# A change to a kernel

A Trainium2 kernel in raw Bass. Each change is traced through the code before it is run; then its result is given, and at the end why.

## The inputs

From the reference program:

~~~python
D_MODEL = 1024
BATCH = 1
SEQ = 256
DEPTH = 2
N_MEM = 256
HEAD_DIM = 64
EPS = 1e-6
MASK_VALUE = -1e9
LB_FLOOR = 1e-30
FOX_W = D_MODEL // 4
FOX_H = FOX_W // HEAD_DIM
FOX_BLOCK = 128
HG_W = D_MODEL // 4
HG_H = HG_W // HEAD_DIM
HG_K = HEAD_DIM
HG_V = HEAD_DIM
HG_CHUNK = 64
M2_W = D_MODEL // 2
M2_P = HEAD_DIM
M2_H = M2_W // M2_P
M2_G = 2
M2_N = 128
M2_CONV = 4
M2_CHUNK = 128
M2_CONV_CH = M2_W + 2 * M2_G * M2_N
D_MIX = FOX_W + HG_W + M2_W
IN_SPLITS = (FOX_W, FOX_W, FOX_W, FOX_H, HG_W, HG_W, HG_W, HG_W, M2_W, M2_CONV_CH, M2_H)
D_IN = 3 * FOX_W + FOX_H + 4 * HG_W + M2_W + M2_CONV_CH + M2_H
XA_H = 4
XA_D = D_MODEL // XA_H
D_FF = 128 * ((8 * D_MODEL // 3 + 127) // 128)
N_EXPERTS = 8
TOP_K = 2
MOE_BLOCK = 128
N_DENSE = (DEPTH + 1) // 2
N_MOE = DEPTH // 2
kernel_name = 'hybrid_fox_hgrn2_ssd_moe_trunk'
~~~

The reference program's inputs, by name, type and shape:

~~~text
x: float32 [1, 256, 1024]
mem: float32 [1, 256, 1024]
mix_norm_w: float32 [2, 1024]
w_in: float32 [2, 1024, 3340]
fox_f_bias: float32 [2, 4]
fox_norm_w: float32 [2, 256]
hg_lb_raw: float32 [2, 256]
hg_norm_w: float32 [2, 256]
m2_conv_w: float32 [2, 4, 1024]
m2_conv_b: float32 [2, 1024]
m2_dt_bias: float32 [2, 8]
m2_a_log: float32 [2, 8]
m2_d: float32 [2, 8]
m2_norm_w: float32 [2, 512]
w_out: float32 [2, 1024, 1024]
xa_norm_w: float32 [2, 1024]
xa_mem_norm_w: float32 [2, 1024]
xa_w_q: float32 [2, 1024, 1024]
xa_w_kv: float32 [2, 1024, 2048]
xa_w_o: float32 [2, 1024, 1024]
ffn_norm_w: float32 [2, 1024]
ffn_w1: float32 [1, 1024, 5632]
ffn_w2: float32 [1, 2816, 1024]
moe_router: float32 [1, 1024, 8]
moe_w1: float32 [1, 8, 1024, 5632]
moe_w2: float32 [1, 8, 2816, 1024]
final_norm_w: float32 [1024]
~~~

## The kernel

This version passes the check below. Parts that the changes do not touch are left out, as marked.

~~~python
from contextlib import ExitStack
import numpy as np
import concourse.bass as bass
from concourse import mybir
ALU = mybir.AluOpType
ACT = mybir.ActivationFunctionType
F32 = mybir.dt.float32
F32R = mybir.dt.float32r
U32 = mybir.dt.uint32
AX = mybir.AxisListType
P = 128
D = 1024
S = 256
NT = S // P
KT = D // P
DEPTH = 2
DFF = 2816
NF = DFF // P
NE = 8
# ... lines 20 to 24 left out
LEVELS = (1, 2, 4, 8, 16, 32, 64)
CW = 2048
RING = 4
XRING = 6
HRING = 3
PASSES = 2
# ... lines 31 to 34 left out
FFN_CHUNKS = W1_CHUNKS + W2_CHUNKS
# ... lines 36 to 71 left out
    for half in LEVELS:
        same = (r[:, None] // (2 * half)) == (r[None, :] // (2 * half))
        masks.append(same & ((r[:, None] // half) % 2 == 0) & ((r[None, :] // half) % 2 == 1))
    return np.stack(masks, axis=1).astype(np.uint32).reshape(P, -1)
def build(nc, x, mem, par, con, lvl, lin_w, ffn_w, out):
    groups = []
    for layer in range(DEPTH):
# ... lines 79 to 84 left out
    def evac_count(g):
        return sum(by_dve(q) == by_dve(g) for q in groups[:GI[g] + 1] if q[0] != "w1")
    def chunk0(layer, name=None):
        base = layer * (LIN_CHUNKS + FFN_CHUNKS)
        return base + (LIN_CHUNKS if name is None else 2 * PIDX[name])
    MOE0 = chunk0(1)
    with ExitStack() as ctx:
        def sb(name, shape, dt=F32):
            return ctx.enter_context(nc.sbuf_tensor(name, shape, dt))[:]
        def sem(name):
            return ctx.enter_context(nc.semaphore(name))
# ... lines 96 to 98 left out
        def over(name, at, n):
            return nc.alloc_sbuf_tensor_at(name, [P, n], F32R, offset=arena_at + 4 * at)[:]
# ... lines 101 to 103 left out
        whi = sb("whi", [P, HRING, CW], F32R)
        h = sb("h", [P, NT, D])
        xn = sb("xn", [P, NT, D])
        xTh, xTl = sb("xTh", [P, KT, S], F32R), sb("xTl", [P, KT, S], F32R)
        mTh, mTl = sb("mTh", [P, KT * S], F32R), sb("mTl", [P, KT * S], F32R)
        memTh, memTl = (m.rearrange("p (k s) -> p k s", k=KT) for m in (mTh, mTl))
        xgh, xgl = (m.rearrange("p (e k s) -> p e k s", e=2, k=KT) for m in (mTh, mTl))
# ... lines 111 to 123 left out
        def carve(at, *shape):
            n = int(np.prod(shape))
            assert at + n <= ARENA, at + n
            v = arena[:, at:at + n]
            if len(shape) == 1:
                return v
            names = "abcd"[:len(shape)]
            return v.rearrange(f"p ({' '.join(names)}) -> p {' '.join(names)}",
                               **{c: s for c, s in zip(names[1:], shape[1:])})
        def const(name):
            return consts[:, CCOL[name][0]:CCOL[name][1]]
        def par_(name, layer=None):
            a, b = PCOL[name if layer is None else (name, layer)]
            return params[:, a:b]
# ... lines 138 to 170 left out
        qX = carve(0, KT, S)
        Px = carve(2048, 4 * NT, S)
        PTx = carve(11264, 4, 2, S)
        hTh, hTl = (over(name, at, NF * S).rearrange("p (f s) -> p f s", f=NF)
# ... lines 175 to 187 stand in the diff
        raw12 = small_(NT * 12).rearrange("p (t c) -> p t c", c=12)
        X12, AX12, EX12, Z12, ZZ12, PO12, SP12, A12 = (
            small_(NT * 12).rearrange("p (t c) -> p t c", c=12) for _ in range(8))
# ... lines 191 to 201 left out
        lg = small_(NT * NE).rearrange("p (t e) -> p t e", e=NE)
        top8 = small_(NT * 8).rearrange("p (t e) -> p t e", e=8)
        idx8 = small_(NT * 8).rearrange("p (t e) -> p t e", e=8)
        idxf = small_(NT * 8).rearrange("p (t e) -> p t e", e=8)
        gd = small_(NT)
        ge = small_(NT)
        gs = small_(NT)
        g12 = small_(2 * NT).rearrange("p (k t) -> p k t", k=2)
        oh = small_(NT * NE).rearrange("p (t e) -> p t e", e=NE)
        routed = small_(NT * NE).rearrange("p (t e) -> p t e", e=NE)
        gates = small_(NT * (NE + 1)).rearrange("p (t e) -> p t e", e=NE + 1)
        pos = small_(PASSES * NT * (NE + 1)).rearrange("p (r t e) -> p r t e", r=PASSES, t=NT)
        most = small_(1)
        over_flag = small_(1)
        pb = ctx.enter_context(nc.psum_tensor("pb", [P, 8, 512], F32))[:]
        slot_loaded = [sem(f"slot_loaded{i}") for i in range(RING)]
        hi_ready = sem("hi_ready")
        lo_ready = sem("lo_ready")
        w_used = sem("w_used")
# ... lines 221 to 235 left out
        lin_dve = sem("lin_dve")
        dve_c = sem("dve_c")
# ... lines 238 to 279 left out
        silu_ready = sem("silu_ready")
        g_ready = sem("g_ready")
        hT_hi = sem("hT_hi")
# ... lines 283 to 288 stand in the diff
        x_loaded = [sem(f"x_loaded{i}") for i in range(XRING)]
        sel_ready = sem("sel_ready")
        gathered = sem("gathered")
        xg_hi = sem("xg_hi")
        xg_lo = sem("xg_lo")
        hid_turned = sem("hid_turned")
        y_hi = sem("y_hi")
# ... lines 296 to 300 left out
        rt_lg = sem("rt_lg")
        rt_d = sem("rt_d")
        rt_e = sem("rt_e")
        fin_ready = sem("fin_ready")
        def moe_chunk(p):
            return MOE0 + p * NE * FFN_CHUNKS
        def projected(eng, name, layer):
            eng.wait_ge(w_used, chunk0(layer, name) + 2)
# ... lines 309 to 314 left out
        def _(sp):
# ... lines 316 to 318 left out
            def load(n, src):
                if n >= RING:
                    sp.wait_ge(w_used, n - RING + 1)
# ... lines 322 to 330 left out
            sp.wait_ge(w_used, chunk0(1, "xo0") + 1)
            def load_experts(p):
                with sp.Fori(0, NE // 2) as pair:
                    for e in range(2):
                        for c in range(FFN_CHUNKS):
                            m = e * FFN_CHUNKS + c
                            sp.wait_ge(w_used, pair * (2 * FFN_CHUNKS) + (moe_chunk(p) + m - XRING + 1))
                            sp.dma_start(xraw_slots[m % XRING], ffn_w[1 + pair * 2 + e, c]
                                         ).then_inc(x_loaded[m % XRING], 16)
            load_experts(0)
            sp.wait_ge(routed_ok, 1)
# ... lines 342 to 345 left out
            sp.dma_start(out.rearrange("b (t p) d -> p (b t) d", p=P), xn[:, :, :]).then_inc(out_sent, 16)
# ... lines 347 to 360 left out
        def _(act):
            split, squares = [0], [0]
            def split_to(n):
                while split[0] <= min(n, MOE0 - 1):
                    m = split[0]
                    act.wait_ge(slot_loaded[m % RING], 16 * (m // RING + 1))
                    if m >= HRING:
                        act.wait_ge(w_used, m - HRING + 1)
                    nc.scalar.activation(whi[:, m % HRING, :], raw[:, m % RING, :], ACT.Copy).then_inc(hi_ready, 1)
# ... lines 370 to 372 left out
            def mean_square(src, by_dve=True):
# ... lines 374 to 376 left out
                nc.scalar.activation(sq[:, 1, :], src[:, 1, :], ACT.Square, scale=D ** -0.5,
                                     accum_out=ssq[:, 1:2]).then_inc(sq_act, 1)
            act.wait_ge(x_in, 16)
            mean_square(h, False)
            act.wait_ge(lbx_ready, 1)
# ... lines 382 to 387 stand in the diff
                    for i in range(2):
                        k = 2 * b + i
                        ins = nc.scalar.activation(dst[:, k, :], pb[:, 4 + b, i * S:(i + 1) * S], ACT.Copy,
                                                   scale=w[:, k:k + 1])
                    ins.then_inc(xT_hi, 1)
            def take(name, layer, *ops):
                after(name, layer)
                projected(act, name, layer)
                b = bank(name, layer)
                for dst, a, z, func, scale, one in ops:
# ... lines 398 to 403 stand in the diff
                return ap.rearrange("p (b a) s -> p b (a s)", b=2)
            for layer in range(DEPTH):
# ... lines 406 to 409 left out
                turn_out(norm_no(layer, "mix"), xTh, par_("mix_w", layer))
# ... lines 411 to 419 left out
                nc.scalar.activation(EX12, AX12, ACT.Exp, scale=-1.0).then_inc(e12_ready, 1)
                nc.scalar.activation(hr, cols(hfT), ACT.Exp, scale=-1.0).then_inc(hg_e, 1)
# ... lines 422 to 458 left out
                nc.scalar.activation(xs, pb[:, 6:8, :], ACT.Copy).then_inc(m2_xs, 1)
# ... lines 460 to 486 left out
                nc.scalar.activation(PTx[:, 0:2, :, :].rearrange("p h m s -> p h (m s)"), pb[:, 4:6, :],
                                     ACT.Copy).then_inc(xa_pta, 1)
                for i in range(2):
                    act.wait_ge(xa_o, 2 * layer + i + 1)
# ... lines 491 to 496 stand in the diff
                    for j in range(NF // 2):
                        split_to(chunk0(0) + 2 * j + 1 + HRING)
                        act.wait_ge(w_used, chunk0(0) + 2 * j + 2)
                        b = 2 * (j % 2)
                        nc.scalar.activation(silu[:, j % 2, :, :], pb[:, b:b + 2, 0:S], ACT.Silu).then_inc(silu_ready, 1)
                        act.wait_ge(g_ready, j + 1)
# ... lines 503 to 526 stand in the diff
                                         ACT.Copy).then_inc(y_hi, 1)
                def selection_turned(expert):
                    act.wait_ge(selT_psum, expert + 1)
                    nc.scalar.activation(selT, pb[:, 6, 0:S], ACT.Copy).then_inc(selT_ready, 1)
                def two_experts(pair, last):
                    for e in range(2):
                        expert = pair * 2 + (e + p * NE)
                        lag = pair * 2 + (e + p * (NE + 1))
                        done = [HRING]
                        def split_experts(m):
                            while done[0] <= m and not (last and e * FFN_CHUNKS + done[0] >= 2 * FFN_CHUNKS):
                                c = e * FFN_CHUNKS + done[0]
                                at = pair * (2 * FFN_CHUNKS) + (moe_chunk(p) + c)
                                act.wait_ge(x_loaded[c % XRING], pair * (2 * FFN_CHUNKS // XRING * 16) + 16 * (
                                    c // XRING + 1 + p * NE * FFN_CHUNKS // XRING))
                                act.wait_ge(w_used, at - HRING + 1)
                                nc.scalar.activation(whi[:, (MOE0 + c) % HRING, :], xraw_slots[c % XRING],
                                                     ACT.Copy).then_inc(hi_ready, 1)
                                done[0] += 1
                        outputs_hi(expert)
                        for j in range(NF // 2):
                            split_experts(2 * j + 1 + HRING)
                            act.wait_ge(w_used, expert * FFN_CHUNKS + (MOE0 + 2 * j + 2))
                            nc.scalar.activation(xsilu[:, j % 2, :], pb[:, j % 2, 0:S], ACT.Silu).then_inc(silu_ready, 1)
                            if j >= 1:
                                hidden_hi(act, j - 1, expert)
                            if j == 1:
                                selection_turned(lag)
                            if j == 8:
                                gathered_hi(lag + 1, 1 - e)
                        split_experts(W1_CHUNKS + HRING)
                        hidden_hi(act, NF // 2 - 1, expert)
                        split_experts(FFN_CHUNKS - 1 + HRING)
                gathered_hi(p * (NE + 1), 0)
                with act.Fori(0, NE // 2 - 1) as pair:
                    two_experts(pair, False)
                two_experts(NE // 2 - 1, True)
                outputs_hi((p + 1) * NE)
                selection_turned(p * (NE + 1) + NE)
            def hidden_hi(eng, j, expert):
                eng.wait_ge(hid_turned, expert * (NF // 2) + (j + 1))
                nc.scalar.activation(hTh[:, 2 * j:2 * j + 2, 0:P],
                                     pb[:, 4 + j % 2, 0:2 * P].rearrange("p (f s) -> p f s", f=2),
                                     ACT.Copy).then_inc(hT_hi, 1)
            experts(0)
# ... lines 572 to 578 stand in the diff
        def _(pe):
            ident = const("ident")
            upto, after, before, ones = const("upto"), const("after"), const("before"), const("ones")
            ones_after = consts[:, CCOL["ones"][0]:CCOL["ones"][0] + 2 * P]
# ... lines 583 to 593 left out
            def split_product(o, lhs, rhs, first, last):
                (lh, ll), (rh, rl) = lhs, rhs
                nc.tensor.matmul(o, lh, rh, start=first, stop=False)
                nc.tensor.matmul(o, lh, rl, start=False, stop=False)
                return nc.tensor.matmul(o, ll, rh, start=False, stop=last)
            def parts(n):
                return whi[:, n % HRING, :], wlo[:, n % RING, :]
            def columns_ready(layer, what, k):
                pe.wait_ge(xT_lo, 4 * norm_no(layer, what) + k // 2 + 1)
            def project(name, layer, act_in, chunks=(0, 1), norm=None):
                g = GI[name, layer]
                prev = groups[g - 2]
                if 0 in chunks and g >= 2 and prev[0] != "w1":
                    pe.wait_ge(lin_dve if by_dve(prev) else lin_act, evac_count(prev))
                b = bank(name, layer)
                for c in chunks:
                    n = chunk0(layer, name) + c
                    pe.wait_ge(lo_ready, n + 1)
# ... lines 612 to 629 left out
                    mm.then_inc(w_used, 1)
            X, M = (xTh, xTl), (memTh, memTl)
            for layer in range(DEPTH):
# ... lines 633 to 638 left out
                pe.wait_ge(lin_act, evac_count(("fq_fk", layer)))
# ... lines 640 to 701 left out
                for hd in range(HG_H):
                    v = vtok[:, :, 256 + hd * DH:256 + (hd + 1) * DH]
                    at = 4 * (hd % 2) + 2 * (hd // 2)
# ... lines 705 to 751 left out
                pe.wait_ge(lin_act, evac_count(("xq1", layer)))
# ... lines 753 to 783 left out
                if layer == 0:
                    pe.wait_ge(lin_dve, evac_count(("xo1", 0)))
                    for j in range(NF // 2):
# ... lines 787 to 789 left out
                        for i in range(2):
                            n = chunk0(0) + 2 * j + i
                            pe.wait_ge(lo_ready, n + 1)
# ... lines 793 to 800 left out
                            mm.then_inc(w_used, 1)
                    for c in range(W2_CHUNKS):
                        n = chunk0(0) + W1_CHUNKS + c
                        pe.wait_ge(hT_lo, c + 1)
                        pe.wait_ge(lo_ready, n + 1)
                        w = [part.rearrange("p (k m) -> p k m", k=2) for part in parts(n)]
                        for k in range(2):
                            f = 2 * c + k
                            for t in range(NT):
                                for half in range(2):
                                    mm = split_product(pb[:, 4 + 2 * t + half, :],
                                                       [part[:, f, t * P:(t + 1) * P] for part in (hTh, hTl)],
                                                       [part[:, k, half * 512:(half + 1) * 512] for part in w],
# ... lines 814 to 833 stand in the diff
                    pe.wait_ge(sel_ready, count + 1)
                    for k in range(KT):
                        for t in range(NT):
                            for i, part in enumerate((xnh, xnl)):
# ... lines 838 to 844 stand in the diff
                    mm.then_inc(selT_psum, 1)
                def spread_outputs(count, t):
                    if t == 0:
                        pe.wait_ge(selT_ready, count + 1)
                        pe.wait_ge(y_lo, count + 1)
                    else:
                        pe.wait_ge(ffn_added, count * 2 + 2)
# ... lines 852 to 857 left out
                pe.wait_ge(xn_lo, 1)
                gather(p * (NE + 1), 0)
                with pe.Fori(0, NE // 2) as pair:
                    for e in range(2):
                        expert = pair * 2 + (e + p * NE)
                        lag = pair * 2 + (e + p * (NE + 1))
                        def turn_hidden(j):
                            pe.wait_ge(g_ready, expert * (NF // 2) + (NF // 2 + j + 1))
# ... lines 866 to 868 left out
                            mm.then_inc(hid_turned, 1)
                        def ready(c):
# ... lines 871 to 880 stand in the diff
                                    mm = split_product(pb[:, j % 2, :], [part[:, e, k, :] for part in (xgh, xgl)],
                                                       [part[:, kk, :] for part in w], k == 0, k == KT - 1)
                                mm.then_inc(w_used, 1)
                            if j >= 1:
                                if j >= 3:
                                    pe.wait_ge(hT_lo, expert * (NF // 2) + (NF // 2 + j - 2))
# ... lines 887 to 893 left out
                            if j == 8:
                                pe.wait_ge(ffn_added, lag * 2 + 3)
                                gather(lag + 1, 1 - e)
                        for c in range(W2_CHUNKS):
                            w = [part.rearrange("p (k m) -> p k m", k=2) for part in ready(W1_CHUNKS + c)]
                            if c == 0:
                                pe.wait_ge(y_lo, lag + 1)
                            pe.wait_ge(hT_lo, expert * (NF // 2) + (NF // 2 + c + 1))
                            for k in range(2):
                                f = 2 * c + k
                                for half in range(2):
                                    mm = split_product(pb[:, 2 + half, :], [part[:, f, 0:P] for part in (hTh, hTl)],
                                                       [part[:, k, half * 512:(half + 1) * 512] for part in w],
                                                       f == 0, f == NF - 1)
                            mm.then_inc(w_used, 1)
                            if c == 0:
# ... lines 910 to 916 stand in the diff
            experts(0)
            pe.wait_ge(routed_ok, 1)
            more = pe.value_load(over_flag[0:1, :].bitcast(U32), min_val=0, max_val=1)
# ... lines 920 to 923 left out
        def _(dve):
            chain, split = [0], [0]
            V = nc.vector
            def link(ins):
                chain[0] += 1
                ins.then_inc(dve_c, 1)
                dve.wait_ge(dve_c, chain[0])
            def split_to(n):
                while split[0] <= min(n, MOE0 - 1):
                    m = split[0]
                    dve.wait_ge(hi_ready, m + 1)
                    V.tensor_tensor(wlo[:, m % RING, :], raw[:, m % RING, :], whi[:, m % HRING, :].bitcast(F32),
                                    ALU.subtract).then_inc(lo_ready, 1)
# ... lines 937 to 943 left out
            def rstd_of(src):
# ... lines 945 to 948 left out
                V.tensor_scalar(ssq[:, 0:NT], ssq[:, 0:NT], EPS, None, ALU.add).then_inc(ss_ready, 1)
# ... lines 950 to 955 left out
            def turn_out(no, hi, lo, w):
                for b in range(4):
                    dve.wait_ge(xT_hi, 4 * no + b + 1)
                    for i in range(2):
                        k = 2 * b + i
                        ins = V.scalar_tensor_tensor(out=lo[:, k, :], in0=pb[:, 4 + b, i * S:(i + 1) * S],
                                                     scalar=w[:, k:k + 1], in1=hi[:, k, :].bitcast(F32),
                                                     op0=ALU.mult, op1=ALU.subtract)
# ... lines 964 to 969 stand in the diff
                for t in (1, 0):
                    hh = h[:, t, half * 512:(half + 1) * 512]
                    V.tensor_tensor(hh, hh, pb[:, b + t, :], ALU.add).then_inc(lin_dve if t == 0 else (
                        rows_ready if half else half0_added), 1)
# ... lines 974 to 982 left out
            link(V.tensor_tensor(lb_s, lbe[:, 0:2], lbe[:, 2:4], ALU.add))
            link(V.reciprocal(lb_s, lb_s))
            for l in range(DEPTH):
                ins = V.tensor_tensor(lbe[:, 2 * l:2 * l + 2], lbe[:, 2 * l:2 * l + 2], lb_s, ALU.mult)
            link(ins)
            V.tensor_tensor(lb[:, 0:2], lbe[:, 0:2], lbe[:, 0:2], ALU.subtract)
            link(V.tensor_tensor(lb[:, 2:4], lbe[:, 0:2], lbe[:, 2:4], ALU.add))
# ... lines 990 to 995 stand in the diff
                else:
                    normalise(h)
                turn_out(norm_no(layer, "mix"), xTh, xTl, par_("mix_w", layer))
# ... lines 999 to 1003 left out
                dve.wait_ge(lin_act, evac_count(("gate_small", layer)))
# ... lines 1005 to 1012 left out
                def convolve(half):
                    after(f"xbc{half}", layer)
                    dve.wait_ge(lin_act, evac_count((f"xbc{half}", layer)))
# ... lines 1016 to 1073 left out
                V.tensor_reduce(nmax[:, 4:8], pb[:, 4:8, P:3 * P], AX.X, ALU.max, negate=True).then_inc(fox_max, 1)
# ... lines 1075 to 1090 left out
                def exponents(lv):
# ... lines 1092 to 1094 left out
                    if lv < NL - 1:
                        half = LEVELS[lv - 1]
# ... lines 1097 to 1149 left out
                    ins = V.tensor_tensor(ALm[:, t, :, :], const("after").unsqueeze(1).to_broadcast([P, M2_H, P]),
                                          bc(A12[:, t, 4:12], P), ALU.mult)
                ins.then_inc(m2_a, 1)
                dve.wait_ge(hg_o, layer + 1)
                V.tensor_copy(xn[:, :, 256:512], pb[:, 7, :].rearrange("p (t c) -> p t c", t=NT)).then_inc(hg_ok, 1)
# ... lines 1155 to 1185 left out
                V.tensor_scalar(ss[:, :, 8:10], ss[:, :, 8:10], 1.0 / 256, EPS, ALU.mult, ALU.add).then_inc(ss_ready, 1)
# ... lines 1187 to 1195 left out
                V.tensor_tensor(xn[:, :, 256:512], xn[:, :, 256:512], gate, ALU.mult).then_inc(xn_ready, 1)
# ... lines 1197 to 1202 left out
                dve.wait_ge(lin_dve, evac_count(("out1", layer)))
# ... lines 1204 to 1221 left out
                for i in range(2):
                    dve.wait_ge(xa_oh, 2 * layer + i + 1)
                    V.tensor_tensor(xTl[:, 4 * i:4 * i + 4, :].rearrange("p (b a) s -> p b (a s)", a=2),
                                    pb[:, 4 + 2 * i:6 + 2 * i, :],
                                    xTh[:, 4 * i:4 * i + 4, :].rearrange("p (b a) s -> p b (a s)", a=2).bitcast(F32),
                                    ALU.subtract).then_inc(xa_ol, 1)
# ... lines 1228 to 1233 stand in the diff
                after("xo1", layer)
                turn_out(norm_no(layer, "ffn"), xTh, xTl, par_("ffn_w", layer))
                if layer == 0:
                    for j in range(NF // 2):
# ... lines 1238 to 1244 left out
                        V.tensor_tensor(hTl[:, 2 * j:2 * j + 2, :], gated[:, j % 2, :, :],
                                        hTh[:, 2 * j:2 * j + 2, :].bitcast(F32), ALU.subtract).then_inc(hT_lo, 1)
                    split_to(chunk0(0) + FFN_CHUNKS - 2 + HRING)
                    dve.wait_ge(w_used, chunk0(0) + FFN_CHUNKS)
                    for t in (1, 0):
                        hh = h[:, t, :].rearrange("p (n c) -> p n c", c=512)
                        V.tensor_tensor(hh, hh, pb[:, 4 + 2 * t:6 + 2 * t, :],
# ... lines 1252 to 1312 stand in the diff
                                    yh.rearrange("p (a c) -> p a c", a=2).bitcast(F32),
                                    ALU.subtract).then_inc(y_lo, 1)
                def add_outputs(count, col, t):
                    dve.wait_ge(spread, count * 2 + (t + 1))
                    for half in range(2):
                        hh = h[:, t, half * 512:(half + 1) * 512]
                        ins = V.scalar_tensor_tensor(out=hh, in0=pb[:, 6 + half, :],
# ... lines 1320 to 1328 stand in the diff
                        lag = pair * 2 + (e + p * (NE + 1))
                        done = [HRING]
                        def split_experts(m):
                            while done[0] <= m and not (last and e * FFN_CHUNKS + done[0] >= 2 * FFN_CHUNKS):
                                c = e * FFN_CHUNKS + done[0]
                                dve.wait_ge(hi_ready, pair * (2 * FFN_CHUNKS) + (moe_chunk(p) + c + 1))
                                V.tensor_tensor(xlo_slots[c % XRING], xraw_slots[c % XRING], whi[:, (MOE0 + c) % HRING, :].bitcast(F32),
                                                ALU.subtract).then_inc(lo_ready, 1)
                                done[0] += 1
                        def hidden_lo(j):
                            dve.wait_ge(hT_hi, expert * (NF // 2) + (NF // 2 + j + 1))
                            V.tensor_tensor(hTl[:, 2 * j:2 * j + 2, 0:P],
                                            pb[:, 4 + j % 2, 0:2 * P].rearrange("p (f s) -> p f s", f=2),
                                            hTh[:, 2 * j:2 * j + 2, 0:P].bitcast(F32),
                                            ALU.subtract).then_inc(hT_lo, 1)
                        outputs_lo(lag)
                        for j in range(NF // 2):
                            split_experts(2 * j + 1 + HRING)
                            dve.wait_ge(silu_ready, expert * (NF // 2) + (NF // 2 + j + 1))
                            V.tensor_tensor(xgated[:, j % 2, :], xsilu[:, j % 2, :], pb[:, j % 2, S:2 * S],
                                            ALU.mult).then_inc(g_ready, 1)
                            if j >= 1:
                                hidden_lo(j - 1)
                            if j == 3:
# ... lines 1353 to 1359 stand in the diff
                                gathered_lo(lag + 1, 1 - e)
                        split_experts(W1_CHUNKS + HRING)
                        hidden_lo(NF // 2 - 1)
                        split_experts(FFN_CHUNKS - 1 + HRING)
                with dve.Fori(0, NE // 2 - 1) as pair:
                    two_experts(pair, False)
                two_experts(NE // 2 - 1, True)
                count = p * (NE + 1) + NE
                outputs_lo(count)
                add_outputs(count, NE, 0)
                add_outputs(count, NE, 1)
                dve.wait_ge(ffn_added, 1 + 2 * (NE + 1) * (p + 1))
# ... lines 1372 to 1378 stand in the diff
            for t in range(NT):
                ins = V.scalar_tensor_tensor(out=xn[:, t, :], in0=h[:, t, :], scalar=rstd[:, t:t + 1],
                                             in1=par_("final_w"), op0=ALU.mult, op1=ALU.mult)
            ins.then_inc(fin_ready, 1)
def kernel(**inputs):
# ... lines 1384 to 1428 left out
    ffn = np.stack([swiglu(a["ffn_w1"][0], a["ffn_w2"][0], False)] +
# ... lines 1430 to 1443 left out
~~~

## The check

Each version is built for the chip and then run in the instruction-level simulator with its race detector on. The run must end, and the outputs must be finite and agree with the reference within bounds. A version can fail by a data race, a semaphore race, a deadlock, NaN or inf, wrong values, a read of memory that it has not written, or a refusal by the build. The simulator fills memory that was never written with NaN and refuses most reads of bytes that still belong to an earlier tile.

## Change 1, to the kernel above

~~~diff
--- before.py
+++ after.py
@@ -175,13 +175,16 @@
                     for name, at in (("hTh", 0), ("hTl", NF * S)))
         silu = carve(11264, 2, 2, S)
         gated = carve(12288, 2, 2, S)
-        xfull = carve(0, KT, S)
         xsilu = carve(11264, 2, S)
         xgated = carve(11776, 2, S)
         sel = over("sel", 12288, 2 * NT * P).rearrange("p (e t s) -> p e t s", e=2, t=NT)
         xnh, xnl = (m.rearrange("p k s -> p (k s)").rearrange("p (t d) -> p t d", t=NT) for m in (xTh, xTl))
         yh, yl = over("yh", 12800, D), over("yl", 13824, D)
         selT = over("selT", 14848, S)
+        rank_before, rank_ones = over("rank_before", 15104, P), over("rank_ones", 15104 + P, P)
+        routed_r = over("routed_r", 15104 + 2 * P, NT * NE).rearrange("p (t e) -> p t e", e=NE)
+        router_hi, router_lo = (over(name, at, KT * NE).rearrange("p (k e) -> p k e", e=NE)
+                                for name, at in (("router_hi", 17440), ("router_lo", 17440 + KT * NE)))
         kvXr = nc.alloc_sbuf_tensor_at("kvXr", [P, 2, CW], F32R, offset=kvX_at)
         xraw_slots = [kvX[:, 0:CW], kvX[:, CW:2 * CW]] + [raw[:, (MOE0 + i) % RING, :] for i in range(RING)]
         xlo_slots = [kvXr[:, 0, :], kvXr[:, 1, :]] + [wlo[:, (MOE0 + i) % RING, :] for i in range(RING)]
@@ -283,6 +286,8 @@
         hT_lo = sem("hT_lo")
         xn_hi = sem("xn_hi")
         xn_lo = sem("xn_lo")
+        router_split = sem("router_split")
+        rank_tables = sem("rank_tables")
         rt_sum = sem("rt_sum")
         rt_rank = sem("rt_rank")
         routed_ok = sem("routed_ok")
@@ -382,6 +387,8 @@
             nc.scalar.activation(lbe, lbe, ACT.Exp).then_inc(lbx_ready, 1)
             split_to(0)
             act.wait_ge(tables_in, 32)
+            nc.scalar.activation(router_hi, par_("router").rearrange("p (k e) -> p k e", e=NE),
+                                 ACT.Copy).then_inc(router_split, 1)
             def turn_out(no, dst, w):
                 for b in range(4):
                     act.wait_ge(turned, 4 * no + b + 1)
@@ -398,6 +405,10 @@
                     src = pb[:, b:b + 2, a:z] if one is None else pb[:, b + one, a:z]
                     ins = nc.scalar.activation(dst, src, func, scale=scale)
                 ins.then_inc(lin_act, 1)
+            def first_chunk(p, c):
+                act.wait_ge(x_loaded[c], 16 * (1 + p * NE * FFN_CHUNKS // XRING))
+                act.wait_ge(w_used, moe_chunk(p) + c - HRING + 1)
+                nc.scalar.activation(whi[:, (MOE0 + c) % HRING, :], xraw_slots[c], ACT.Copy).then_inc(hi_ready, 1)
             def cols(ap):
                 return ap.rearrange("p a s -> p (a s)")
             def tiles(ap):
@@ -491,6 +502,11 @@
                     nc.scalar.activation(xTh[:, 4 * i:4 * i + 4, :].rearrange("p (b a) s -> p b (a s)", a=2),
                                          pb[:, 4 + 2 * i:6 + 2 * i, :], ACT.Copy).then_inc(xa_oh, 1)
                 after("xo1", layer)
+                if layer == DEPTH - 1:
+                    first_chunk(0, 0)
+                    first_chunk(0, 1)
+                    nc.scalar.activation(rank_before, const("before"), ACT.Copy)
+                    nc.scalar.activation(rank_ones, const("ones"), ACT.Copy).then_inc(rank_tables, 1)
                 mean_square(h)
                 turn_out(norm_no(layer, "ffn"), xTh, par_("ffn_w", layer))
                 if layer == 0:
@@ -503,24 +519,20 @@
                         nc.scalar.activation(hTh[:, 2 * j:2 * j + 2, :], gated[:, j % 2, :, :],
                                              ACT.Copy).then_inc(hT_hi, 1)
                     split_to(chunk0(0) + FFN_CHUNKS - 2 + HRING)
-            def first_chunks(p):
-                for c in range(HRING):
-                    act.wait_ge(x_loaded[c], 16 * (1 + p * NE * FFN_CHUNKS // XRING))
-                    act.wait_ge(w_used, moe_chunk(p) + c - HRING + 1)
-                    nc.scalar.activation(whi[:, (MOE0 + c) % HRING, :], xraw_slots[c], ACT.Copy).then_inc(hi_ready, 1)
-            first_chunks(0)
-            act.wait_ge(rt_sum, 1)
+            act.wait_ge(rt_lg, 1)
             nc.scalar.activation(xnh, xn, ACT.Copy).then_inc(xn_hi, 1)
+            first_chunk(0, 2)
             act.wait_ge(rt_d, 1)
             nc.scalar.activation(ge, gd, ACT.Exp).then_inc(rt_e, 1)
             def experts(p):
                 def gathered_hi(expert, e):
-                    act.wait_ge(gathered, expert + 1)
-                    for k in range(KT):
-                        w = par_("ffn_w", 1)
-                        ins = nc.scalar.activation(xgh[:, e, k, :], pb[:, 6 + k // 4, (k % 4) * P:(k % 4 + 1) * P],
-                                                   ACT.Copy, scale=w[:, k:k + 1])
-                    ins.then_inc(xg_hi, 1)
+                    w = par_("ffn_w", 1)
+                    for half in range(2):
+                        act.wait_ge(gathered, expert * 2 + (half + 1))
+                        for k in range(4 * half, 4 * half + 4):
+                            ins = nc.scalar.activation(xgh[:, e, k, :], pb[:, 6 + k // 4, (k % 4) * P:(k % 4 + 1) * P],
+                                                       ACT.Copy, scale=w[:, k:k + 1])
+                        ins.then_inc(xg_hi, 1)
                 def outputs_hi(expert):
                     act.wait_ge(w_used, expert * FFN_CHUNKS + MOE0)
                     nc.scalar.activation(yh.rearrange("p (a c) -> p a c", a=2), pb[:, 2:4, :],
@@ -572,7 +584,8 @@
             act.wait_ge(routed_ok, 1)
             more = act.value_load(over_flag[0:1, :].bitcast(U32), min_val=0, max_val=1)
             with act.If(more):
-                first_chunks(1)
+                for c in range(HRING):
+                    first_chunk(1, c)
                 experts(1)
             mean_square(h)
         @block.tensor
@@ -814,20 +827,24 @@
                                                        f == 0, f == NF - 1)
                         mm.then_inc(w_used, 1)
                     pe.wait_ge(ffn_added, 1)
-            router = par_("router").rearrange("p (k e) -> p k e", e=NE)
+            pe.wait_ge(router_split, 2)
+            for t in range(NT):
+                pe.wait_ge(lin_dve, evac_count((f"xo{t}", 1)))
+            for k in range(KT):
+                columns_ready(1, "ffn", k)
+                for t in range(NT):
+                    c = slice(t * P, (t + 1) * P)
+                    mm = split_product(pb[:, t, 0:NE], (xTh[:, k, c], xTl[:, k, c]),
+                                       (router_hi[:, k, :], router_lo[:, k, :]), k == 0, k == KT - 1)
+            mm.then_inc(rt_lg, 1)
+            pe.wait_ge(rank_tables, 1)
             pe.wait_ge(rt_sum, 1)
-            for t in range(NT):
-                for k in range(KT):
-                    mm = nc.tensor.matmul(pb[:, 4, t * NE:(t + 1) * NE], xfull[:, k, t * P:(t + 1) * P],
-                                          router[:, k, :], start=(k == 0), stop=(k == KT - 1))
-            mm.then_inc(rt_lg, 1)
-            pe.wait_ge(rt_sum, 2)
-            rank = pb[:, 5, :]
-            nc.tensor.matmul(rank[:, 0:NE], before, routed[:, 0, :], start=True, stop=True)
-            nc.tensor.matmul(rank[:, NE:2 * NE], ones, routed[:, 0, :], start=True, stop=False)
-            nc.tensor.matmul(rank[:, NE:2 * NE], before, routed[:, 1, :], start=False, stop=True)
-            nc.tensor.matmul(rank[:, 2 * NE:3 * NE], ones, routed[:, 0, :], start=True, stop=False)
-            nc.tensor.matmul(rank[:, 2 * NE:3 * NE], ones, routed[:, 1, :], start=False,
+            nc.tensor.matmul(pb[:, 2, 0:NE], rank_before, routed_r[:, 0, :], start=True, stop=True)
+            nc.tensor.matmul(pb[:, 2, NE:2 * NE], rank_ones, routed_r[:, 0, :], start=True, stop=False)
+            nc.tensor.matmul(pb[:, 2, NE:2 * NE], rank_before, routed_r[:, 1, :], start=False,
+                             stop=True).then_inc(rt_rank, 1)
+            nc.tensor.matmul(pb[:, 3, 0:NE], rank_ones, routed_r[:, 0, :], start=True, stop=False)
+            nc.tensor.matmul(pb[:, 3, 0:NE], rank_ones, routed_r[:, 1, :], start=False,
                              stop=True).then_inc(rt_rank, 1)
             def experts(p):
                 def gather(count, e):
@@ -838,7 +855,8 @@
                                 mm = nc.tensor.matmul(pb[:, 6 + k // 4, (k % 4) * P:(k % 4 + 1) * P],
                                                       part[:, t, k * P:(k + 1) * P], sel[:, e, t, :],
                                                       start=(t + i == 0), stop=(t + i == NT))
-                    mm.then_inc(gathered, 1)
+                        if k % 4 == 3:
+                            mm.then_inc(gathered, 1)
                 def turn_selection(count, e):
                     for t in range(NT):
                         mm = nc.tensor.transpose(pb[:, 6, t * P:(t + 1) * P], sel[:, e, t, :].bitcast(F32), ident)
@@ -871,10 +889,11 @@
                             pe.wait_ge(lo_ready, expert * FFN_CHUNKS + (MOE0 + c + 1))
                             n = MOE0 + e * FFN_CHUNKS + c
                             return whi[:, n % HRING, :], xlo_slots[(n - MOE0) % XRING]
-                        pe.wait_ge(xg_lo, lag + 1)
                         for j in range(NF // 2):
                             pe.wait_ge(g_ready, expert * (NF // 2) + (NF // 2 + max(0, j - 1)))
                             for c in range(2):
+                                if j == 0:
+                                    pe.wait_ge(xg_lo, lag * 2 + (c + 1))
                                 w = [part.rearrange("p (k m) -> p k m", k=KT // 2) for part in ready(2 * j + c)]
                                 for kk in range(KT // 2):
                                     k = c * (KT // 2) + kk
@@ -910,7 +929,7 @@
                                 pe.wait_ge(hT_lo, expert * (NF // 2) + (2 * (NF // 2) - 2))
                                 turn_hidden(NF // 2 - 1)
                 count = p * (NE + 1) + NE
-                pe.wait_ge(xg_lo, count + 1)
+                pe.wait_ge(xg_lo, count * 2 + 2)
                 turn_selection(count, 1)
                 spread_outputs(count, 0)
                 spread_outputs(count, 1)
@@ -964,6 +983,10 @@
                     ins.then_inc(xT_lo, 1)
             def bc(ap, n):
                 return ap.unsqueeze(2).to_broadcast([P, ap.shape[1], n])
+            def first_chunk(p, c):
+                dve.wait_ge(hi_ready, moe_chunk(p) + c + 1)
+                V.tensor_tensor(xlo_slots[c], xraw_slots[c], whi[:, (MOE0 + c) % HRING, :].bitcast(F32),
+                                ALU.subtract).then_inc(lo_ready, 1)
             def add_rows(name, layer, half):
                 projected(dve, name, layer)
                 b = bank(name, layer)
@@ -990,6 +1013,9 @@
             link(V.tensor_tensor(lb[:, 2:4], lb[:, 2:4], lbe[:, 0:2], ALU.subtract))
             V.tensor_scalar(lb1m, lb, -1.0, 1.0, ALU.mult, ALU.add)
             link(V.tensor_scalar(lbfl, lb, FLOOR, None, ALU.max))
+            dve.wait_ge(router_split, 1)
+            V.tensor_tensor(router_lo, par_("router").rearrange("p (k e) -> p k e", e=NE),
+                            router_hi.bitcast(F32), ALU.subtract).then_inc(router_split, 1)
             for layer in range(DEPTH):
                 if layer == 0:
                     split_to(0)
@@ -1228,6 +1254,9 @@
                 after("xq1", layer)
                 add_rows("xo0", layer, 0)
                 after("xo0", layer)
+                if layer == DEPTH - 1:
+                    first_chunk(0, 0)
+                    first_chunk(0, 1)
                 add_rows("xo1", layer, 1)
                 dve.wait_ge(lin_dve, evac_count(("xo1", layer)))
                 normalise(h)
@@ -1252,61 +1281,62 @@
                                         ALU.add).then_inc(rows_ready if t else ffn_added, 1)
                     dve.wait_ge(ffn_added, 1)
             dve.wait_ge(xT_lo, 4 * norm_no(1, "ffn") + 4)
-            V.tensor_tensor(xfull, xTh.bitcast(F32), xTl.bitcast(F32), ALU.add).then_inc(rt_sum, 1)
-            def first_chunks(p):
-                for c in range(HRING):
-                    dve.wait_ge(hi_ready, moe_chunk(p) + c + 1)
-                    V.tensor_tensor(xlo_slots[c], xraw_slots[c], whi[:, (MOE0 + c) % HRING, :].bitcast(F32),
-                                    ALU.subtract).then_inc(lo_ready, 1)
-            dve.wait_ge(xn_hi, 1)
-            V.tensor_tensor(xnl, xn, xnh.bitcast(F32), ALU.subtract).then_inc(xn_lo, 1)
+            V.memset(gates, 0.0)
+            V.memset(pos, 4.0 * S)
+            V.memset(sel[:, 1, :, :].bitcast(F32), 0.0)
             dve.wait_ge(rt_lg, 1)
-            link(V.tensor_copy(lg, pb[:, 4, 0:NT * NE].rearrange("p (t e) -> p t e", e=NE)))
+            link(V.tensor_copy(lg, pb[:, 0:NT, 0:NE]))
             for t in range(NT):
                 link(V.max(top8[:, t, :], lg[:, t, :]))
                 link(V.max_index(idx8[:, t, :].bitcast(U32), top8[:, t, :], lg[:, t, :]))
-                V.tensor_copy(idxf[:, t, :], idx8[:, t, :].bitcast(U32))
-                ins = V.tensor_tensor(gd[:, t:t + 1], top8[:, t, 1:2], top8[:, t, 0:1], ALU.subtract)
-            ins.then_inc(rt_d, 1)
-            link(V.memset(gates, 0.0))
+                ins = V.tensor_copy(idxf[:, t, :], idx8[:, t, :].bitcast(U32))
+            link(ins)
             iota8 = const("iota")[:, 0:NE]
             for t in range(NT):
                 V.tensor_scalar(oh[:, t, :], iota8, idxf[:, t, 0:1], None, ALU.is_equal)
                 ins = V.tensor_scalar(lg[:, t, :], iota8, idxf[:, t, 1:2], None, ALU.is_equal)
             link(ins)
-            V.tensor_tensor(routed, oh, lg, ALU.add).then_inc(rt_sum, 1)
-            first_chunks(0)
+            V.tensor_tensor(routed_r, oh, lg, ALU.add).then_inc(rt_sum, 1)
+            link(V.tensor_tensor(routed, oh, lg, ALU.add))
+            link(V.tensor_scalar(routed, routed, -4.0 * S, 4.0 * S, ALU.mult, ALU.add))
+            V.tensor_tensor(gd, top8[:, :, 1], top8[:, :, 0], ALU.subtract).then_inc(rt_d, 1)
+            dve.wait_ge(xn_hi, 1)
+            V.tensor_tensor(xnl, xn, xnh.bitcast(F32), ALU.subtract).then_inc(xn_lo, 1)
+            dve.wait_ge(rt_rank, 1)
+            link(V.tensor_tensor(pos[:, 0, :, 0:NE], routed, pb[:, 2, 0:NT * NE].rearrange("p (t e) -> p t e", e=NE),
+                                 ALU.add))
+            def select_tokens(p, col, e):
+                for t in range(NT):
+                    ins = V.tensor_scalar(sel[:, e, t, :], const("iota"), pos[:, p, t, bass.ds(col, 1)], None,
+                                          ALU.is_equal)
+                ins.then_inc(sel_ready, 1)
+            def gathered_lo(count, e):
+                w = par_("ffn_w", 1)
+                for half in range(2):
+                    dve.wait_ge(xg_hi, count * 2 + (half + 1))
+                    for k in range(4 * half, 4 * half + 4):
+                        ins = V.scalar_tensor_tensor(
+                            out=xgl[:, e, k, :], in0=pb[:, 6 + k // 4, (k % 4) * P:(k % 4 + 1) * P],
+                            scalar=w[:, k:k + 1], in1=xgh[:, e, k, :].bitcast(F32), op0=ALU.mult, op1=ALU.subtract)
+                    ins.then_inc(xg_lo, 1)
+            select_tokens(0, 0, 0)
+            gathered_lo(0, 0)
+            first_chunk(0, 2)
             dve.wait_ge(rt_e, 1)
             link(V.tensor_scalar(gs, ge, 1.0, None, ALU.add))
             link(V.reciprocal(g12[:, 0, :], gs))
             link(V.tensor_tensor(g12[:, 1, :], g12[:, 0, :], ge, ALU.mult))
             for t in range(NT):
                 V.tensor_scalar(oh[:, t, :], oh[:, t, :], g12[:, 0, t:t + 1], None, ALU.mult)
-            link(V.tensor_scalar(lg[:, 0, :], lg[:, 0, :], g12[:, 1, 0:1], None, ALU.mult))
-            link(V.tensor_scalar(lg[:, 1, :], lg[:, 1, :], g12[:, 1, 1:2], None, ALU.mult))
-            link(V.tensor_tensor(gates[:, :, 1:NE + 1], oh, lg, ALU.add))
-            dve.wait_ge(rt_rank, 1)
-            link(V.memset(pos, 4.0 * S))
-            link(V.tensor_scalar(oh, routed, -4.0 * S, 4.0 * S, ALU.mult, ALU.add))
-            link(V.tensor_tensor(pos[:, 0, :, 0:NE], oh, pb[:, 5, 0:NT * NE].rearrange("p (t e) -> p t e", e=NE), ALU.add))
-            link(V.tensor_scalar(pos[:, 1, :, 0:NE], pos[:, 0, :, 0:NE], -float(P), None, ALU.add))
-            link(V.tensor_reduce(most, pb[:, 5, 2 * NE:3 * NE], AX.X, ALU.max))
+                ins = V.tensor_scalar(lg[:, t, :], lg[:, t, :], g12[:, 1, t:t + 1], None, ALU.mult)
+            link(ins)
+            V.tensor_tensor(gates[:, :, 1:NE + 1], oh, lg, ALU.add)
+            V.tensor_scalar(pos[:, 1, :, 0:NE], pos[:, 0, :, 0:NE], -float(P), None, ALU.add)
+            dve.wait_ge(rt_rank, 2)
+            link(V.tensor_reduce(most, pb[:, 3, 0:NE], AX.X, ALU.max))
             V.tensor_scalar(over_flag.bitcast(U32), most, float(P), None, ALU.is_gt).then_inc(routed_ok, 1)
             dve.wait_ge(routed_ok, 1)
             def experts(p):
-                def select_tokens(col, e):
-                    for t in range(NT):
-                        ins = V.tensor_scalar(sel[:, e, t, :], const("iota"), pos[:, p, t, bass.ds(col, 1)], None,
-                                              ALU.is_equal)
-                    ins.then_inc(sel_ready, 1)
-                def gathered_lo(count, e):
-                    dve.wait_ge(xg_hi, count + 1)
-                    w = par_("ffn_w", 1)
-                    for k in range(KT):
-                        ins = V.scalar_tensor_tensor(
-                            out=xgl[:, e, k, :], in0=pb[:, 6 + k // 4, (k % 4) * P:(k % 4 + 1) * P],
-                            scalar=w[:, k:k + 1], in1=xgh[:, e, k, :].bitcast(F32), op0=ALU.mult, op1=ALU.subtract)
-                    ins.then_inc(xg_lo, 1)
                 def outputs_lo(count):
                     dve.wait_ge(y_hi, count + 1)
                     V.tensor_tensor(yl.rearrange("p (a c) -> p a c", a=2), pb[:, 2:4, :],
@@ -1320,9 +1350,10 @@
                                                      scalar=gates[:, t, bass.ds(col, 1)], in1=hh,
                                                      op0=ALU.mult, op1=ALU.add)
                     ins.then_inc(ffn_added, 1)
-                V.memset(sel[:, 1, :, :].bitcast(F32), 0.0)
-                select_tokens(0, 0)
-                gathered_lo(p * (NE + 1), 0)
+                if p:
+                    V.memset(sel[:, 1, :, :].bitcast(F32), 0.0)
+                    select_tokens(p, 0, 0)
+                    gathered_lo(p * (NE + 1), 0)
                 def two_experts(pair, last):
                     for e in range(2):
                         expert = pair * 2 + (e + p * NE)
@@ -1353,7 +1384,7 @@
                                 add_outputs(lag, pair * 2 + e, 0)
                             if j == 4:
                                 dve.wait_ge(selT_psum, lag + 1)
-                                select_tokens(pair * 2 + (e + 1), 1 - e)
+                                select_tokens(p, pair * 2 + (e + 1), 1 - e)
                             if j == 6:
                                 add_outputs(lag, pair * 2 + e, 1)
                             if j == 8:
@@ -1372,7 +1403,8 @@
             experts(0)
             more = dve.value_load(over_flag[0:1, :].bitcast(U32), min_val=0, max_val=1)
             with dve.If(more):
-                first_chunks(1)
+                for c in range(HRING):
+                    first_chunk(1, c)
                 experts(1)
             V.memset(ssq[:, 1:2], 0.0).then_inc(rows_ready, 1)
             rstd_of(h)
~~~

### Trace

1. The hunks in order.
 - Arena: `xfull` goes. `rank_before`, `rank_ones`, `routed_r` (15104 to 15376) and `router_hi`, `router_lo` (17440 to 17568) arrive as F32R.
 - Semaphores `router_split` and `rank_tables` are new.
 - ACT: router split at start; `first_chunk(p, c)`; chunks 0 and 1 plus the rank tables before the layer loop's last `mean_square`; `xnh` waits for `rt_lg`; chunk 2 next; `gathered_hi` in halves.
 - PE: router logits to banks 0 and 1 from split operands; ranks to banks 2 and 3; `rt_rank` reaches 2; `gathered` and `xg_lo` count two per gather.
 - DVE: `router_lo`, early chunks, early memsets, reordered routing, first selection and gather ahead of the gates; `most` from bank 3.

2. Does a new tile overlap a live one? `selT` ends at 14848+256 = 15104. `rank_before` is 15104 to 15232, `rank_ones` to 15360, `routed_r` to 15376. Printed tiles below are `hTl` to 11264, `PTx` to 13312 and `yl` to 14848. `router_hi` is 17440 to 17504 and `router_lo` 17504 to 17568. `ARENA` and the other layer carves are left out, so nothing printed overlaps.

3. Who writes the router operands? ACT waits `tables_in` 32, copies the high part and increments `router_split`. DVE waits for 1, subtracts and increments. PE waits for 2. DVE's increment follows ACT's by its wait, so no other pair can make 2. DVE reaches this after its earlier `lbe` work; ACT needs loads and DVE's first `lbx_ready` increment before it, which DVE raises ahead of its `router_split` wait. No cycle appears.

4. Early chunks. FFN_CHUNKS is 22+11 = 33. `first_chunk(0, 0)` waits `w_used >= MOE0-2`, `first_chunk(0, 1)` `MOE0-1`, chunk 2 `MOE0`. Those are exactly the last uses of the three `whi` slots. Can DVE's chunks before `add_rows("xo1")` hang? PE's xo1 needs lo parts through MOE0-1. DVE made them before `add_rows("xo1")` in the old order, so by `after("xo0", 1)` at the latest. PE then raises `w_used` to MOE0 without the new chunks, apart from the bank wait on `groups[g-2]`, evacuated earlier. ACT gets through `after("xo1")`, whose splits precede. Hi and lo order stays 0, 1, 2. In pass 1, 264/6 = 44, so `x_loaded` waits for 16*45, as before.

5. Logits. Banks 0 and 1 were projection banks. PE waits `lin_dve` for xo0 and xo1 of layer 1; `add_rows` does t=1, then t=0 with that increment, so banks 0 to 3 are free. For k=0, `columns_ready` asks for 4*no+1; for k=7, 4*no+4. t=0 and t=1 interleave, but in different banks, so each `start` clears only its own bits. The last product increments `rt_lg`; matmuls complete in order per the Trainium skill's TensorE page, so both banks are complete. The three-product split keeps nearly fp32 precision.

6. Overwriting `xTh`. ACT writes `xnh` after `rt_lg`, when PE has read all of `xTh` and DVE has finished (`xT_lo`). DVE writes `xnl` after `xn_hi`. PE's gather waits `xn_lo` 1. Closed by those waits.

7. Routing arithmetic. `top8`, `idx8` and `idxf` are linked before their readers. `routed_r` is written before `rt_sum` 1, and the tables before `rank_tables` 1. In bank 2 columns 0:8 finish before the next `start=True` clears bits; data stays. Columns 8:16 open and add `rank_before`. `rt_rank` 1 follows. Bank 3 takes two `rank_ones` products, then 2. `routed` becomes 1024 minus 1024*routed, linked; `pos` adds bank 2's 16 columns. The result matches the old formula. `routed` must not feed PE afterwards; PE uses `routed_r`.

8. Order of gates. `gd` raises `rt_d`; ACT computes `ge` and raises `rt_e` before `gathered_hi`. DVE waits `xn_hi`, `rt_rank` 1, selects, then waits `xg_hi`. ACT needs `rt_d`, already raised before these waits. No cycle. `g12`, `oh`, `lg` are linked before reads. `pos[:, 1]` reads a linked `pos[:, 0]`. `over_flag` reads a linked `most`.

9. Early memsets. `sel[:, 1]` is words 12544 to 12800, formerly in `PTx`. Its readers finished before xo1 could finish. For p=0 nothing rewrites it before PE's first turned selection; `sel_ready` 1 follows the memset. `gates` column 0 stays zero and `pos` column NE stays 1024.

10. Half gathers. Count 0: `gathered` 1 covers k 0 to 3 in bank 6, 2 covers bank 7. ACT reads bank 6 while PE writes bank 7, and DVE may read bank 6 while ACT reads bank 7: different banks. PE's chunk c at j=0 waits `xg_lo` lag*2+c+1, covering k = 4c to 4c+3, just what c uses. A middle lag 4 waits 9 and 10; final count 8 waits 18. Pass 1 starts at lag 9 with 19, after 18 of pass 0. The next gather still waits `ffn_added`.

11. Reuse of banks 0 to 3. PE's expert write to bank 0 follows `rt_sum` 1, after the linked `lg` copy. PE's W2 writes wait `y_lo`, after DVE's bank 3 reduction. ACT's `outputs_hi(0)` reads `pb[:, 2:4, :]` with `w_used >= MOE0`, already true. Can that meet rank work? ACT has first passed `gathered` 2, behind the rank matmuls in PE's order and behind DVE's bank 2 read through `sel_ready`. The bank 3 read by `V.tensor_reduce(most, pb[:, 3, 0:NE], ...)` has no edge against it.

12. How close is that pair? Both are reads, so no bytes can change. The PSUM page says simultaneous ACT and DVE reads of one bank still collide. ACT starts right after the second `xg_hi`; 1024 elements take about 1 µs. DVE after the same point does four PSUM operations, about 1 µs, then the 2048-column subtraction of chunk 2, about 2.2 µs, then the linked gate chain. The reduction comes over 3 µs after ACT starts, so no overlap in time is expected. A detector that demands order between reads would object; this is possible, not certain.

13. Values read by `outputs_hi(0)` are finite ranks and old xo results, multiplied by zero selection and zero gate. No NaN arises.

14. Weighing: waits, counts and data follow correctly. The riskiest new access is the bank 3 reduction beside ACT's dummy output read, closed only by both being reads and by the long DVE work between. The forecast is a pass, with a bank conflict as the remaining danger.

Verdict before the run: it passes the check (chance of passing: 69 in 100).

### Result

The version failed with a data race.

~~~text
PsumBankConflict: PSUM bank conflict (core 0): DVE READ(pb) and the earlier Activation READ(pb) both use PSUM bank 3, partitions 0-31, and nothing orders them: the earlier instruction is Activation instruction #337 and engine DVE is only synchronized with Activation instructions through #336.
Prior Instruction I-2112 : ACT Activation wait:S[w_used]>=R[Activation_tmp_2109] out=[dt.float32r@yh_53_set:[[1024, 128], [1, 1024]]] in=[dt.float32@pb_set+1024:[[4096, 128], [1, 1024]], 0, 1, 0] func=ActivationFunctionType.Copy  update:S[y_hi]++1
Current Instruction I-12503 : DVE TensorReduce wait:S[rt_rank]>=2 out=[dt.float32@small_set+466:[[600, 128], [1, 1]]] in=[dt.float32@pb_set+1536:[[4096, 128], [1, 8]]] op=AluOpType.max axis=AxisListType.X  update:S[dve_c]++1
~~~

## Trying a fix

Step 11 names the missing edge: DVE I-12503, `most` from bank 3, against Activation #337, I-2112, in `outputs_hi(0)`; DVE knows Activation only through #336. Step 12's timing supplies no edge. The linked reduction belongs before `select_tokens(0, 0, 0)`, whose `sel_ready` leads through `gathered` to Activation.

~~~diff
--- before.py
+++ after.py
@@ -1306,4 +1306,6 @@
             link(V.tensor_tensor(pos[:, 0, :, 0:NE], routed, pb[:, 2, 0:NT * NE].rearrange("p (t e) -> p t e", e=NE),
                                  ALU.add))
+            dve.wait_ge(rt_rank, 2)
+            link(V.tensor_reduce(most, pb[:, 3, 0:NE], AX.X, ALU.max))
             def select_tokens(p, col, e):
                 for t in range(NT):
@@ -1333,6 +1335,4 @@
             V.tensor_tensor(gates[:, :, 1:NE + 1], oh, lg, ALU.add)
             V.tensor_scalar(pos[:, 1, :, 0:NE], pos[:, 0, :, 0:NE], -float(P), None, ALU.add)
-            dve.wait_ge(rt_rank, 2)
-            link(V.tensor_reduce(most, pb[:, 3, 0:NE], AX.X, ALU.max))
             V.tensor_scalar(over_flag.bitcast(U32), most, float(P), None, ALU.is_gt).then_inc(routed_ok, 1)
             dve.wait_ge(routed_ok, 1)
~~~

The linked reduction ends before `sel_ready` 1; PE's gather waits for that and Activation's `outputs_hi(0)` follows `gathered` 2, the same chain that covers bank 2. PE issues both rank increments before the gather, so the earlier wait closes no cycle. `gates` and `pos[:, 1]` still finish before DVE passes `routed_ok`. The remaining risk is a hidden fault in the expert loops, which the failed run may not have reached. Chance of passing: 87 in 100.

The patched version passed the check.

The run confirms that the earlier reduction removes the conflict and that the check found no further fault in the expert loops it ran; the patched version was not run on a chip. The patch cures the fault: DVE's bank 3 read now precedes ACT's through `sel_ready` and `gathered`. It gives up starting the first selection and gather ahead of the total's read: `sel_ready` 1 now stands behind `rt_rank` 2 and the reduction.

## Why change 1 failed

The deciding rule is on the Trainium skill's PSUM page: ACT and DVE may not be in one bank and quadrant together, reads included. Before the change the total lay in bank 5 and was read ahead of the first selection.

A chip is exposed too: the page reports an error and wrong data for overlapping reads, and a wrong `most` can flip `over_flag`. Whether these two would overlap in time is not run.

The trace in hindsight. Step 11 found the exact pair and wrote that the reduction "has no edge against it". Step 12 then excused it: "Both are reads, so no bytes can change". The check asks for order, and colliding readers can get wrong data. Estimated durations are no semaphore edge, so step 14's "closed only by both being reads and by the long DVE work between" closed nothing, and step 12's "possible, not certain" understated a pair that no wait ordered.

The diff showed the lost protection: the removed line read `pb[:, 5, 2 * NE:3 * NE]`, and it stood before `select_tokens`. Change 1 removed both safeguards; the patched version restores the second and keeps the total in bank 3.

Step 10's separation of banks 6 and 7 and step 7's rank arithmetic agree with the printed lines.

To carry over. When a PSUM result moves to another bank, or its reader moves behind a handoff that releases another engine, list every access to its bank, dummy first-trip reads included, and require a chain of semaphore waits between any two engines that touch the same 32-partition quadrant of that bank, even for two reads; estimated time between them is not one.
